# Expert turns of the mixture-of-experts rounds: order of the gate and up matmuls, the first gather, and the host layout of the expert weights

A Trainium2 kernel in raw Bass, reviewed for correctness before it was run.

## The reference

~~~python
import math
import jax, jax.numpy as jnp
from jax import lax
import numpy as np
D_MODEL = 1024
BATCH = 1
SEQ = 128
DEPTH = 2
DEC_BATCH = 1
DEC_SEQ = 128
PAST_LEN = 128
GRID_W = 64
EPS = 1e-6
MIN_GATE = 1e-30
ROPE_BASE = 10000.0
Q_BLOCK = 128
H_DA = 8
DA_QK = 32
DA_V = 64
H_RET = 4
RET_DK = 64
RET_DV = 64
RET_CHUNK = 64
H_HG = 4
HG_DK = 64
HG_DV = 64
HG_CHUNK = 16
D_DA_QK = H_DA * 2 * DA_QK
D_DA_V = H_DA * DA_V
D_RET_QK = H_RET * RET_DK
D_RET_V = H_RET * RET_DV
D_HG_K = H_HG * HG_DK
D_HG_V = H_HG * HG_DV
IN_SPLITS = (D_DA_QK, D_DA_QK, D_DA_V,
             D_RET_QK, D_RET_QK, D_RET_V, D_RET_V,
             D_HG_K, D_HG_K, D_HG_K, D_HG_V, D_HG_V)
D_IN = 2 * D_DA_QK + D_DA_V + 2 * D_RET_QK + 2 * D_RET_V + 3 * D_HG_K + 2 * D_HG_V
D_MIX = D_DA_V + D_RET_V + D_HG_V
N_EXPERTS = 16
N_GROUPS = 4
EXPERTS_PER_GROUP = 4
TOP_K = 2
D_EXPERT = 512
MASKED_SCORE = -2.0
kernel_name = "hybrid_diffusion_prefix_step"
def rmsnorm(x, w):
    xf = x.astype(jnp.float32)
    y = xf * lax.rsqrt(jnp.mean(xf * xf, axis=-1, keepdims=True) + EPS)
    return (y * w.astype(jnp.float32)).astype(x.dtype)
def _split_columns(h):
    parts, start = [], 0
    for size in IN_SPLITS:
        parts.append(h[..., start:start + size])
        start += size
    return parts
def rope_tables(n_tokens):
    rows = n_tokens // GRID_W
    pos_r = jnp.repeat(jnp.arange(rows, dtype=jnp.float32), GRID_W)
    pos_c = jnp.tile(jnp.arange(GRID_W, dtype=jnp.float32), rows)
    n_freq = DA_QK // 4
    inv = ROPE_BASE ** (-jnp.arange(n_freq, dtype=jnp.float32) / n_freq)
    ang = jnp.concatenate([pos_r[:, None] * inv, pos_c[:, None] * inv], axis=-1)
    return jnp.cos(ang), jnp.sin(ang)
def apply_rope(x, cos, sin):
    xp = x.reshape(*x.shape[:-1], DA_QK // 2, 2)
    x1, x2 = xp[..., 0], xp[..., 1]
    c = cos[None, :, None, None, :].astype(x.dtype)
    s = sin[None, :, None, None, :].astype(x.dtype)
    return jnp.stack([x1 * c - x2 * s, x1 * s + x2 * c], axis=-1).reshape(x.shape)
def diff_attention(q, k, v, lam):
    B, Lq = q.shape[0], q.shape[1]
    nb = Lq // Q_BLOCK
    qb = q.reshape(B, nb, Q_BLOCK, *q.shape[2:]).swapaxes(0, 1)
    scale = DA_QK ** -0.5
    def block(qblk):
        s = jnp.einsum('bqhrd,bkhrd->brhqk', qblk, k, preferred_element_type=jnp.float32) * scale
        p = jax.nn.softmax(s, axis=-1)
        w = (p[:, 0] - lam * p[:, 1]).astype(v.dtype)
        return jnp.einsum('bhqk,bkhd->bqhd', w, v)
    out = lax.map(block, qb)
    return out.swapaxes(0, 1).reshape(B, Lq, *v.shape[2:])
def chunk_recurrence(q, k, v, log_a, s0, chunk):
    f32 = jnp.float32
    B, H, L, _ = q.shape
    n = L // chunk
    rs = lambda t: t.astype(f32).reshape(B, H, n, chunk, t.shape[-1])
    q, k, v, la = rs(q), rs(k), rs(v), rs(log_a)
    b = jnp.cumsum(la, axis=-2)
    b_end = b[..., -1:, :]
    mask = jnp.tril(jnp.ones((chunk, chunk), dtype=bool))[:, :, None]
    diff = b[..., :, None, :] - b[..., None, :, :]
    decay = jnp.where(mask, jnp.exp(jnp.minimum(diff, 0.0)), 0.0)
    if la.shape[-1] == 1:
        scores = jnp.einsum('bhncd,bhnsd->bhncs', q, k) * decay[..., 0]
    else:
        scores = jnp.einsum('bhncd,bhnsd,bhncsd->bhncs', q, k, decay)
    o_intra = jnp.einsum('bhncs,bhnse->bhnce', scores, v)
    kv = jnp.einsum('bhncd,bhnce->bhnde', k * jnp.exp(b_end - b), v)
    a_chunk = jnp.exp(b_end[..., 0, :])
    def step(S, inp):
        a_c, kv_c = inp
        return a_c[..., :, None] * S + kv_c, S
    s_fin, s_prev = lax.scan(step, s0.astype(f32),
                             (jnp.moveaxis(a_chunk, 2, 0), jnp.moveaxis(kv, 2, 0)))
    s_prev = jnp.moveaxis(s_prev, 0, 2)
    o_inter = jnp.einsum('bhncd,bhnde->bhnce', q * jnp.exp(b), s_prev)
    return (o_intra + o_inter).reshape(B, H, L, v.shape[-1]), s_fin
def bidir_recurrence(q, k_f, k_b, v, la_f, la_b, s0_f, s0_b, chunk):
    flip = lambda t: jnp.flip(t, axis=2)
    o_f, s_f = chunk_recurrence(q, k_f, v, la_f, s0_f, chunk)
    o_b, s_b = chunk_recurrence(flip(q), flip(k_b), flip(v), flip(la_b), s0_b, chunk)
    return o_f + flip(o_b), s_f, s_b
def token_mixers(hn, l, p, ctx):
    f32 = jnp.float32
    B, L, _ = hn.shape
    proj = jnp.einsum('bld,de->ble', hn, p['w_in'][l])
    (da_q, da_k, da_v, r_q, r_k, r_v, r_g, g_q, g_ff, g_fb, g_i, g_g) = _split_columns(proj)
    lam_init = 0.8 - 0.6 * math.exp(-0.3 * l)
    lp = p['da_lambda'][l].astype(f32)
    lam = jnp.exp(jnp.sum(lp[0] * lp[1])) - jnp.exp(jnp.sum(lp[2] * lp[3])) + lam_init
    q = rmsnorm(da_q.reshape(B, L, H_DA, 2, DA_QK), p['da_qnorm'][l])
    k = rmsnorm(da_k.reshape(B, L, H_DA, 2, DA_QK), p['da_knorm'][l])
    v = da_v.reshape(B, L, H_DA, DA_V)
    if ctx is None:
        o_da = diff_attention(q, k, v, lam)
        s_ret0 = jnp.zeros((B, 2, H_RET, RET_DK, RET_DV), f32)
        s_hg0 = jnp.zeros((B, 2, H_HG, HG_DK, HG_DV), f32)
    else:
        ctx_k, ctx_v, s_ret0, s_hg0 = ctx
        cos, sin = rope_tables(L)
        q = apply_rope(q, cos, sin)
        k_lat = apply_rope(k, cos, sin)
        o_da = diff_attention(q, jnp.concatenate([k_lat, ctx_k.astype(k_lat.dtype)], axis=1),
                              jnp.concatenate([v, ctx_v.astype(v.dtype)], axis=1), lam)
    o_da = rmsnorm(o_da, p['da_subln'][l]) * (1.0 - lam_init)
    to_heads = lambda t, h, d: t.reshape(B, L, h, d).transpose(0, 2, 1, 3)
    rq = to_heads(r_q, H_RET, RET_DK)
    rk = to_heads(r_k, H_RET, RET_DK) * (RET_DK ** -0.5)
    rv = to_heads(r_v, H_RET, RET_DV)
    log_gamma = -jnp.exp(p['ret_decay'][l].astype(f32))
    la = lambda g: jnp.broadcast_to(g[None, :, None, None], (B, H_RET, L, 1))
    o_ret, sr_f, sr_b = bidir_recurrence(rq, rk, rk, rv, la(log_gamma[0]), la(log_gamma[1]),
                                         s_ret0[:, 0], s_ret0[:, 1], RET_CHUNK)
    o_ret = o_ret.transpose(0, 2, 1, 3).astype(hn.dtype)
    o_ret = rmsnorm(o_ret, p['ret_norm'][l]) * jax.nn.silu(r_g.reshape(B, L, H_RET, RET_DV))
    p_lb = jax.nn.softmax(p['hg_lb'].astype(f32), axis=0)
    lb = (jnp.cumsum(p_lb, axis=0) - p_lb[0])[l].reshape(H_HG, 1, HG_DK)
    hq = to_heads(jax.nn.silu(g_q), H_HG, HG_DK)
    zf = to_heads(g_ff, H_HG, HG_DK).astype(f32)
    zb = to_heads(g_fb, H_HG, HG_DK).astype(f32)
    log_f = lambda z: jnp.log(jnp.maximum(lb + (1.0 - lb) * jax.nn.sigmoid(z), MIN_GATE))
    one_minus_f = lambda z: (1.0 - lb) * jax.nn.sigmoid(-z)
    hv = to_heads(g_i, H_HG, HG_DV)
    o_hg, sh_f, sh_b = bidir_recurrence(hq, one_minus_f(zf), one_minus_f(zb), hv, log_f(zf), log_f(zb),
                                        s_hg0[:, 0], s_hg0[:, 1], HG_CHUNK)
    o_hg = o_hg.transpose(0, 2, 1, 3).astype(hn.dtype)
    o_hg = rmsnorm(o_hg, p['hg_norm'][l]) * jax.nn.silu(g_g.reshape(B, L, H_HG, HG_DV))
    mixed = jnp.concatenate([o_da.reshape(B, L, D_DA_V), o_ret.reshape(B, L, D_RET_V),
                             o_hg.reshape(B, L, D_HG_V)], axis=-1)
    out = jnp.einsum('blm,md->bld', mixed, p['w_out'][l])
    if ctx is None:
        return out, (k, v, jnp.stack([sr_f, sr_b], axis=1), jnp.stack([sh_f, sh_b], axis=1))
    return out, None
def moe(h, l, p):
    f32 = jnp.float32
    B, L, _ = h.shape
    scores = jax.nn.sigmoid(jnp.einsum('bld,de->ble', h, p['w_router'], preferred_element_type=f32))
    sel = scores + p['router_bias'].astype(f32)
    group_score = jnp.sum(lax.top_k(sel.reshape(B, L, N_GROUPS, EXPERTS_PER_GROUP), TOP_K)[0], axis=-1)
    best_group = jnp.argmax(group_score, axis=-1)
    in_group = best_group[..., None] == jnp.arange(N_GROUPS)
    masked = jnp.where(jnp.repeat(in_group, EXPERTS_PER_GROUP, axis=-1), sel, MASKED_SCORE)
    _, idx = lax.top_k(masked, TOP_K)
    w = jnp.take_along_axis(scores, idx, axis=-1)
    w = w / jnp.sum(w, axis=-1, keepdims=True)
    gate = jnp.sum(jax.nn.one_hot(idx, N_EXPERTS, dtype=f32) * w[..., None], axis=-2)
    hg = jnp.einsum('bld,edf->blef', h, p['w_gate'][l])
    hu = jnp.einsum('bld,edf->blef', h, p['w_up'][l])
    act = jax.nn.silu(hg) * hu
    return jnp.einsum('blef,ble,efd->bld', act, gate.astype(act.dtype), p['w_down'][l])
def layer(x, cond, l, p, ctx):
    mod = jnp.einsum('...d,de->...e', jax.nn.silu(cond), p['w_ada'][l]) + p['b_ada'][l]
    mod = mod.reshape(-1, 1, 6 * D_MODEL)
    sh1, sc1, g1, sh2, sc2, g2 = jnp.split(mod, 6, axis=-1)
    hn = rmsnorm(x, p['norm_mix'][l]) * (1.0 + sc1) + sh1
    mix, ctx_tensors = token_mixers(hn, l, p, ctx)
    x = x + g1 * mix
    hn = rmsnorm(x, p['norm_ffn'][l]) * (1.0 + sc2) + sh2
    x = x + g2 * moe(hn, l, p)
    return x, ctx_tensors
def setup_inputs(seed: int = 0) -> dict:
    key = jax.random.key(seed)
    ks = jax.random.split(key, 32)
    nrm = lambda k, shape, s=1.0: s * jax.random.normal(k, shape, jnp.float32)
    ret_base = -(5.0 + jnp.arange(H_RET, dtype=jnp.float32)) * math.log(2.0)
    return {
        "x_prompt": nrm(ks[0], (BATCH, SEQ, D_MODEL)),
        "x_sample": nrm(ks[1], (DEC_BATCH, DEC_SEQ, D_MODEL)),
        "cache_k": nrm(ks[2], (DEC_BATCH, DEPTH, PAST_LEN, H_DA, 2, DA_QK)),
        "cache_v": nrm(ks[3], (DEC_BATCH, DEPTH, PAST_LEN, H_DA, DA_V)),
        "state_ret": nrm(ks[4], (DEC_BATCH, DEPTH, 2, H_RET, RET_DK, RET_DV), 0.5),
        "state_hgrn": nrm(ks[5], (DEC_BATCH, DEPTH, 2, H_HG, HG_DK, HG_DV), 0.5),
        "c": nrm(ks[6], (DEC_BATCH, D_MODEL)),
        "c_ctx": nrm(ks[7], (D_MODEL,)),
        "w_in": nrm(ks[8], (DEPTH, D_MODEL, D_IN), D_MODEL ** -0.5),
        "w_out": nrm(ks[9], (DEPTH, D_MIX, D_MODEL), D_MIX ** -0.5),
        "w_ada": nrm(ks[10], (DEPTH, D_MODEL, 6 * D_MODEL), 0.5 * D_MODEL ** -0.5),
        "b_ada": nrm(ks[11], (DEPTH, 6 * D_MODEL), 0.01),
        "norm_mix": 1.0 + nrm(ks[12], (DEPTH, D_MODEL), 0.01),
        "norm_ffn": 1.0 + nrm(ks[13], (DEPTH, D_MODEL), 0.01),
        "da_qnorm": 1.0 + nrm(ks[14], (DEPTH, DA_QK), 0.01),
        "da_knorm": 1.0 + nrm(ks[15], (DEPTH, DA_QK), 0.01),
        "da_lambda": nrm(ks[16], (DEPTH, 4, DA_QK), 0.1),
        "da_subln": 1.0 + nrm(ks[17], (DEPTH, DA_V), 0.01),
        "ret_decay": ret_base + nrm(ks[18], (DEPTH, 2, H_RET), 0.1),
        "ret_norm": 1.0 + nrm(ks[19], (DEPTH, RET_DV), 0.01),
        "hg_lb": nrm(ks[20], (DEPTH, D_HG_K), 0.1),
        "hg_norm": 1.0 + nrm(ks[21], (DEPTH, HG_DV), 0.01),
        "w_router": nrm(ks[22], (D_MODEL, N_EXPERTS), D_MODEL ** -0.5),
        "router_bias": nrm(ks[23], (N_EXPERTS,), 0.01),
        "w_gate": nrm(ks[24], (DEPTH, N_EXPERTS, D_MODEL, D_EXPERT), D_MODEL ** -0.5),
        "w_up": nrm(ks[25], (DEPTH, N_EXPERTS, D_MODEL, D_EXPERT), D_MODEL ** -0.5),
        "w_down": nrm(ks[26], (DEPTH, N_EXPERTS, D_EXPERT, D_MODEL), D_EXPERT ** -0.5),
    }
def reference(x_prompt, x_sample, cache_k, cache_v, state_ret, state_hgrn, c, c_ctx,
              w_in, w_out, w_ada, b_ada, norm_mix, norm_ffn, da_qnorm, da_knorm, da_lambda,
              da_subln, ret_decay, ret_norm, hg_lb, hg_norm, w_router, router_bias,
              w_gate, w_up, w_down):
    p = dict(w_in=w_in, w_out=w_out, w_ada=w_ada, b_ada=b_ada, norm_mix=norm_mix,
             norm_ffn=norm_ffn, da_qnorm=da_qnorm, da_knorm=da_knorm, da_lambda=da_lambda,
             da_subln=da_subln, ret_decay=ret_decay, ret_norm=ret_norm, hg_lb=hg_lb,
             hg_norm=hg_norm, w_router=w_router, router_bias=router_bias,
             w_gate=w_gate, w_up=w_up, w_down=w_down)
    x = x_prompt
    ks_, vs_, srs_, shs_ = [], [], [], []
    for l in range(DEPTH):
        x, (k_l, v_l, sr_l, sh_l) = layer(x, c_ctx, l, p, None)
        ks_.append(k_l)
        vs_.append(v_l)
        srs_.append(sr_l)
        shs_.append(sh_l)
    y_prompt = x
    new_cache_k = jnp.stack(ks_, axis=1)
    new_cache_v = jnp.stack(vs_, axis=1)
    new_state_ret = jnp.stack(srs_, axis=1)
    new_state_hgrn = jnp.stack(shs_, axis=1)
    x = x_sample
    for l in range(DEPTH):
        x, _ = layer(x, c, l, p, (cache_k[:, l], cache_v[:, l], state_ret[:, l], state_hgrn[:, l]))
    y_sample = x
    return (y_prompt, y_sample, new_cache_k, new_cache_v, new_state_ret, new_state_hgrn)
_drawn_inputs = setup_inputs
def setup_inputs(seed=0):
    import zlib
    import numpy as np
    out = dict(_drawn_inputs(seed))
    spreads = {}
    factors = {'state_hgrn': 4.72,
     'norm_mix': 2.701,
     'da_qnorm': 4.52,
     'da_knorm': 14.134,
     'da_subln': 32.592,
     'ret_norm': 31.296,
     'hg_norm': 26.56,
     'cache_k': 8.0,
     'norm_ffn': 4.935,
     'router_bias': 3.422}
    for name, (base, spread) in spreads.items():
        noise = np.random.default_rng([zlib.crc32(name.encode()), seed]).standard_normal(out[name].shape)
        drawn = base * np.exp(spread * noise) if base else spread * noise
        out[name] = __import__('jax').numpy.asarray(drawn.astype(out[name].dtype))
    for name, factor in factors.items():
        out[name] = (out[name] * factor).astype(out[name].dtype)
    return out
~~~

## The kernel before

This version passed the check below.

Parts that the change does not touch are left out, as marked.

~~~python
import itertools
import math
from contextlib import ExitStack
import numpy as np
import concourse.bass as bass
from concourse import mybir
from concourse.alu_op_type import AluOpType as ALU
P = 128
D = 1024
KC = D // P
L = 2
NG = 2
D_IN = 3840
NH, DQ, DV = 8, 32, 64
HR, DR = 4, 64
NE, DE = 16, 512
KE = DE // P
SLOTS = 64
EPS = 1e-6
NLV = 7
N_ROW = 392
RING = 8
N_SLOTS = 13
HOME = {"eP": 8, "wT": 9, "qc": 10, "ra": 11, "kd": 12}
TURN_ORDER = ((10, 2, 3, 4, 5, 11, 12, 6, 7, 0, 1),
              (10, 4, 5, 6, 7, 11, 12, 0, 1, 2, 3))
KEPT = ("e0", "kc", "es", "wT", "e1", "hn", "xy", "fa")
TURN_LOADS = 12
KEPT_AT = 3
KH = KC // 2
BLK = 512
FAR = 1024.0
IN_BLOCKS = (("f", 2816, 512), ("q", 2560, 256), ("a", 0, 512), ("b", 512, 512),
             ("i", 3328, 512), ("r", 1536, 512), ("v", 1024, 512), ("s", 2048, 512))
IN_AT = {name: sum(n for _, _, n in IN_BLOCKS[:i]) for i, (name, _, _) in enumerate(IN_BLOCKS)}
ADA_BEHIND = ((0, 2, 3, 3, 4, 4, 4, 4), (0, 0, 3, 3, 3, 2, 0, 0))
AT_CHANGE = 5
FIRST_SLOT = (0, 2)
T_Q, T_K, T_V, T_RV, T_RG, T_GI, T_GG = 0, 512, 1024, 1536, 1792, 2048, 2304
T_OF = {"a": T_Q, "b": T_K, "v": T_V, "s": T_RV, "i": T_GI}
N_TOK = 2560
LN_LOW = 2.0 ** -60
GRID_W = 64
def host_constants():
# ... lines 45 to 62 left out
    ang = np.concatenate([np.repeat(np.arange(rows), GRID_W)[:, None] * inv, np.tile(np.arange(GRID_W), rows)[:, None] * inv], -1)
# ... lines 64 to 67 left out
    c["over"] = np.tile(np.array([[-1.0] + [float(i * SLOTS) for i in range(1, NG * P // SLOTS)]]), (P, 1))
    c["slot"] = np.tile(np.arange(SLOTS)[None], (P, 1))
    c["token"] = np.tile(np.arange(NG * P)[None] - FAR, (P, 1))
    c["rank4"] = np.tile(np.arange(4, 0, -1)[None], (P, 1))
    li = [0.8 - 0.6 * math.exp(-0.3 * l) for l in range(L)]
    c["lami"] = np.tile(np.array([[a, 1.0 - a] for a in li]).reshape(1, -1), (P, 1))
# ... lines 74 to 101 left out
TURNS = NE // 2
SPREAD_FROM = TURNS // 2
SECTIONS = [f"{w}{l}" for l in range(L) for w in "LTA"] + ["end"]
class Counts:
# ... lines 106 to 127 left out
    def last_value(self):
        return self.value(*self.last)
    def claim(self, b):
        where, n = self.led.made(f"bank{b}_claim")
        t = self.led.totals
# ... lines 133 to 153 left out
def build(nc, io, known, final=False):
    f32 = mybir.dt.float32
    AF = mybir.ActivationFunctionType
    AX = mybir.AxisListType.X
# ... lines 158 to 161 left out
    with ExitStack() as ctx:
        sems = {}
        def S(name):
            if name not in sems:
                sems[name] = ctx.enter_context(nc.semaphore(name))
            return sems[name]
        def sb(name, *shape):
            return ctx.enter_context(nc.sbuf_tensor(name, [P, *shape], f32))
        ps = ctx.enter_context(nc.psum_tensor("ps", [P, 8, BLK], f32))
# ... lines 171 to 177 left out
        C = {}
# ... lines 179 to 213 left out
        X, Y = xy[:, 0], xy[:, 1]
        fa = sb("fa", 2 * HR * NG * P)
        F = fa[:, 0:HR * NG * P].rearrange("p (h t) -> p h t", h=HR)
        A = fa[:, HR * NG * P:2 * HR * NG * P].rearrange("p (g h t) -> p g h t", g=NG, h=HR)
# ... lines 218 to 230 left out
        roundsi = ctx.enter_context(nc.sbuf_tensor("roundsi", [P, L + 1], mybir.dt.int32))
        blocksi = ctx.enter_context(nc.sbuf_tensor("blocksi", [P, L + 1], mybir.dt.int32))
        rowno = [ctx.enter_context(nc.sbuf_tensor(f"rowno{i}", [P, 1], mybir.dt.int32)) for i in range(2)]
        rownof = sb("rownof", 1)
        rt = sb("rt", 14, NG, NE)
        bestno = ctx.enter_context(nc.sbuf_tensor("bestno", [P, NG, 8], mybir.dt.uint32))
# ... lines 237 to 283 left out
        ADA = {"x": (0, 1), "g": (2, 5), "y": (3, 4)}
        EARLY = [(0, "x", k) for k in range(KC)]
        IN_CHANGE = [(1, "g", k) for k in range(AT_CHANGE)]
        LATER = [[(0, "g", k) for k in range(KC)] + [(0, "y", k) for k in range(KC)] + [(1, "x", k) for k in range(KC)],
# ... lines 288 to 295 left out
        def _(sp):
# ... lines 297 to 301 left out
            def load(dst_cols, src, s=None):
# ... lines 303 to 307 left out
                for w in SECTIONS:
                    t[(f"slot{s}_used", w)] = t.get((f"slot{s}_load", w), 0)
                sp.wait_ge(S(f"slot{s}_used"), c.value(f"slot{s}_used", where, n - 1))
                sp.dma_start(dst_cols(s), src).then_inc(S(f"slot{s}_loaded"), 16)
            def load_ada(l, what, k):
                wide = lambda s: ring[:, s:s + 1].rearrange("p o k n -> p o (k n)").rearrange("p o (v n) -> p o v n", v=2)
                a, b = ADA[what]
                load(wide, w_ada[:, one(l), k, a:b + 1:b - a])
            for l in range(L):
# ... lines 317 to 329 left out
                def keep(home, *labels):
                    for label in labels:
                        sp.wait_ge(c.of(*label), c.at(*label))
                        sp.sem_inc(S("homes_seen"), 1)
                    sp.dma_start(kept[home], experts[KEPT.index(home), KEPT_AT]).then_inc(S(f"{home}_kept"), 16)
                if l == 0:
                    for step in EARLY:
                        load_ada(*step)
                steps = iter(LATER[l])
                if l:
                    for home in ("wT", "e1"):
                        sp.wait_ge(S(f"{home}_spent"), c.cum[l])
                        sp.sem_inc(S("homes_seen"), 1)
                for (name, col, n), behind in zip(IN_BLOCKS, ADA_BEHIND[l]):
# ... lines 344 to 372 left out
                with sp.Fori(TURNS * c.cum[l] + 1 if l else 1, until) as r:
                    nth = sp.snap(r % TURNS)
                    for at, s in enumerate(TURN_ORDER[l]):
                        sp.wait_ge(S(f"slot{s}_used"), led.value(f"slot{s}_used", f"T{l}", 0, c.cum, 0) + r)
                        sp.dma_start(flat_slot(s), experts[bass.ds(nth, 1), load_of(at)].rearrange("i p m -> p (i m)")).then_inc(S(f"slot{s}_loaded"), 16)
                    sp.wait_ge(S("blocks"), l + 2)
                    sp.reg_load(until, blocksi[0:1, one(l + 1)])
# ... lines 380 to 382 left out
        def _(pe):
# ... lines 384 to 386 left out
            def mm(*a, **k):
                ins = nc.tensor.matmul(*a, **k)
                return ins
            def pay(ins):
                if owed:
                    s = owed.pop(0)
                    ins.then_inc(S(f"{s}_spent" if s in KEPT else f"slot{s}_used"), 1)
                return ins
            def slot(s=None):
                if s is None:
                    s = n_slots[0] % RING
                    n_slots[0] += 1
                pe.wait_ge(S(f"slot{s}_loaded"), c.loads(s))
                return s
            def sweep(out, lhs, rhs, n, free_group=False):
# ... lines 402 to 406 left out
            def step_pattern(i, d):
                return C["tri"][:, (2 * i + d) * P:(2 * i + d + 1) * P]
            def bank_of_transposes(label, sources, b=None):
                if b is None:
                    b = (0, 3)[n_tr[0] % 2]
                    n_tr[0] += 1
                pe.wait_ge(S(f"bank{b}_free"), c.claim(b))
                for i, src in enumerate(sources):
                    last = nc.tensor.transpose(ps[:, b, i * P:(i + 1) * P], src, C["ident"][:])
                    if i < len(sources) - 1:
                        pay(last)
                last.then_inc(c.fills(b, *label), 1)
            def transposed(stage, rows, g, banks=(None, None)):
                pe.wait_ge(c.of(rows, g), c.at(rows, g))
                xv = xs[:, g].rearrange("p (k q) -> p k q", k=KC)
                for h in range(2):
# ... lines 423 to 426 left out
            def claim_for_norm():
                b = (0, 3)[n_tr[0] % 2]
                n_tr[0] += 1
                pe.wait_ge(S(f"bank{b}_free"), c.claim(b))
                return b
            def normalized_group(stage, factors, g, ahead=None, first=None):
                xv = xs[:, g].rearrange("p (k q) -> p k q", k=KC)
                for h in range(2):
# ... lines 435 to 450 left out
            def ada_step(l, what, k):
                b = 1
                if k == 0:
                    pe.wait_ge(S(f"bank{b}_free"), c.claim(b))
                s = slot()
                cols = ring[:, s].rearrange("p k n -> p (k n)")
# ... lines 457 to 468 left out
            for l in range(L):
# ... lines 470 to 472 left out
                def modulation_by_feature(l, norm, b=0):
                    pe.wait_ge(c.of("modX", l, norm), c.at("modX", l, norm))
                    pe.wait_ge(S(f"bank{b}_free"), c.claim(b))
                    for k in range(KH):
                        last = nc.tensor.transpose(ps[:, b, k * P:(k + 1) * P], modX[:, k * P:(k + 1) * P], C["ident"][:])
# ... lines 478 to 502 left out
                def next_bank():
                    b = next(turn_of_banks)
                    pe.wait_ge(S(f"bank{b}_free"), c.claim(b))
                    return b
                def by_head(name, p, ss):
# ... lines 508 to 590 left out
                def diagonal(g):
                    pe.wait_ge(c.of("hq"), c.at("hq"))
                    b = 4 + 2 * g
                    pe.wait_ge(S(f"bank{b}_free"), c.claim(b))
                    for h in range(HR):
                        last = mm(ps[:, b, h * P:(h + 1) * P], X[:, h, tok(g)], Y[:, h, tok(g)], start=True, stop=True)
                    last.then_inc(c.fills(b, "hD", g), 1)
                def level(g, lv):
                    b = 4 + 2 * g
                    for r in range(2):
                        pe.wait_ge(S(f"bank{b + r}_free"), c.claim(b + r))
                    pe.wait_ge(c.of("hX", g, lv), c.at("hX", g, lv))
                    pe.wait_ge(c.of("hY", g, lv), c.at("hY", g, lv))
# ... lines 604 to 628 left out
                def end_state(i, name, vals, b=2):
                    pe.wait_ge(S(f"bank{b}_free"), c.claim(b))
                    pe.wait_ge(c.of(name + "kdS"), c.at(name + "kdS"))
                    for h in range(HR):
# ... lines 633 to 638 left out
                def da_scores(g, p):
                    nk, nm = 1 + g, 4 // (1 + g)
                    for j in range(4):
                        pe.wait_ge(S(f"bank{4 + j}_free"), c.claim(4 + j))
                    pe.wait_ge(c.of("qT", g), c.at("qT", g))
                    pe.wait_ge(c.of("kT", g), c.at("kT", g))
# ... lines 645 to 654 left out
                def da_weights(g, p):
                    s, n = eslot(g, p), (1 + g) * P
                    pe.wait_ge(c.of("wP", g, p), c.at("wP", g, p))
                    for i in range(2):
                        srcs = [eP[:, s, 2 * hd * n + i * P:2 * hd * n + (i + 1) * P] if g else eP[:, s, 2 * (4 * i + hd) * n:(2 * (4 * i + hd) + 1) * n] for hd in range(4)]
                        bank_of_transposes(("wPT", g, p, i), srcs, next(turn_of_banks))
                def da_values(g, p):
                    s, n = eslot(g, p), 8 // (1 + g)
                    pe.wait_ge(c.of("projS", "v", g), c.at("projS", "v", g))
                    b = next_bank()
                    for i in range(2):
                        if c.of("wT", g, p, i) is not S(f"bank{b}_free"):
                            pe.wait_ge(c.of("wT", g, p, i), c.at("wT", g, p, i))
                    for hd in range(n):
# ... lines 669 to 673 left out
                def ret_scores(g):
                    for hl in range(2):
                        pe.wait_ge(S(f"bank{4 + 2 * g + hl}_free"), c.claim(4 + 2 * g + hl))
                    pe.wait_ge(c.of("projS", "r", 0), c.at("projS", "r", 0))
                    pe.wait_ge(c.of("projS", "r", 1), c.at("projS", "r", 1))
# ... lines 679 to 698 left out
                def open_block(name):
                    blocks[name] = [slot(RING), slot(RING + 1)] if name == "f" else [slot(), slot()]
                    return blocks[name]
                def ada_behind(name):
# ... lines 703 to 757 left out
                hg_values(1)
                bank_of_transposes(("ctxkT", 1), [ctxk[:, m * P:(m + 1) * P] for m in range(4)], next(turn_of_banks))
                ss = open_block("v")
                b = by_token("v", 0, 0, ss)
# ... lines 762 to 779 left out
                da_weights(1, 1)
                bank_of_transposes(("rkd",), [rkT[:, hp, tok(0)] for hp in range(2)], next(turn_of_banks))
                b = by_token("s", 1, 0, ss)
                ret_values(0)
# ... lines 784 to 789 left out
                def out_of(n, g, between=None):
                    ss = out_slots[n // 2]
                    b = 4 + 2 * (n % 2) + g
                    pe.wait_ge(S(f"bank{b}_free"), c.claim(b))
                    for k in range(KC):
                        if k == KH and between is not None:
                            between()
                        last = mm(ps[:, b, 0:256], hnT[:, k, tok(g)], by_k(ss[k // KH], BLK)[:, k % KH, 256 * (n % 2):256 * (n % 2 + 1)], start=(k == 0), stop=(k == KC - 1))
                        if k < KC - 1:
                            pay(last)
                    last.then_inc(c.fills(b, "out", n, g), 1)
                    if g and n % 2:
                        owed.extend(ss)
                out_slots = [[slot(), slot()]]
                copied_group("mix", 0)
                out_of(0, 0)
                out_of(1, 0)
                transposed("mix", "mixed", 1)
                end_state(0, "r", T_RV)
                out_slots.append([slot(), slot()])
                out_of(2, 0)
                out_of(3, 0)
# ... lines 812 to 814 left out
                normalized_group("hn2", "xn2", 0)
                pe.wait_ge(S("bank1_free"), c.claim(1))
                pe.wait_ge(c.of("router_sums"), c.at("router_sums"))
                mm(ps[:, 1, 0:NE], C["ones"][:], router_sums, start=True, stop=True).then_inc(c.fills(1, "router_shift"), 1)
                out_of(2, 1)
                xk = x[:, 1].rearrange("p (k q) -> p k q", k=KC)
                def first_columns():
                    pe.wait_ge(c.of("x1_begun", 1), c.at("x1_begun", 1))
                    bank_of_transposes(("xcol", 0), [xk[:, k, :] for k in range(0, 4)])
                    bank_of_transposes(("xcol", 1), [xk[:, k, :] for k in range(4, 6)])
                out_of(3, 1, first_columns)
                pe.wait_ge(S("bank2_free"), c.claim(2))
                copied_group("hn2", 0)
                sweep(ps[:, 2, 0:NE], lambda k: hnT[:, k, tok(0)], lambda k: wrt[:, k, :], KC).then_inc(c.fills(2, "router", 0), 1)
                pe.wait_ge(c.of("x1", 1), c.at("x1", 1))
                bank_of_transposes(("xcol", 2), [xk[:, k, :] for k in range(6, 8)])
                pe.wait_ge(c.of("router_scaled"), c.at("router_scaled"))
                pe.wait_ge(S("bank1_free"), c.claim(1))
                for k in range(KC):
                    if k in (0, 4, 6):
# ... lines 835 to 838 left out
                for b in range(4, 8):
                    pe.wait_ge(S(f"bank{b}_free"), c.claim(b))
                    mm(ps[:, b, :], zeros[:, 0:P], zeros[:, 0:BLK], start=True, stop=False, skip_group_check=True)
                def row_bank(g, h, b=None):
                    bank_of_transposes(("rows", g, h), [hnT[:, 4 * h + k, g * P:(g + 1) * P] for k in range(4)], b)
                for h in range(2):
                    row_bank(0, h, 2 - h)
                for b in range(4, 8):
                    mm(ps[:, b, :], zeros[:, 0:P], zeros[:, 0:BLK], start=False, stop=False, skip_group_check=True)
                copied_group("hn2", 1)
                for h in range(2):
                    row_bank(1, h)
                if l + 1 < L:
                    modulation_by_feature(l + 1, 0, 3)
                pe.wait_ge(S("bank2_free"), c.claim(2))
                pe.wait_ge(c.of("picks", 0), c.at("picks", 0))
                picked = rt[:, 13]
                mm(ps[:, 2, 0:NG * NE], step_pattern(1, 1), picked.rearrange("p g e -> p (g e)"), start=True, stop=False, skip_group_check=True)
                mm(ps[:, 2, NE:2 * NE], C["ones"][:], picked[:, 0], start=False, stop=True, skip_group_check=True).then_inc(c.fills(2, "ahead"), 1)
                pe.wait_ge(S("bank1_free"), c.claim(1))
                for g in range(NG):
                    last = mm(ps[:, 1, 0:NE], C["ones"][:], picked[:, g], start=(g == 0), stop=(g == 1))
                last.then_inc(c.fills(1, "counts"), 1)
                for g in range(NG):
                    for h in range(2):
                        pe.wait_ge(c.of("rowsS", g, h), c.at("rowsS", g, h))
                pe.wait_ge(S("bank0_free"), c.claim(0))
                mm(ps[:, 0, :], zeros[:, 0:P], zeros[:, 0:BLK], start=True, stop=True).then_inc(c.fills(0, "idle"), 1)
                mm(ps[:, 0, :], zeros[:, 0:P], zeros[:, 0:BLK], start=True, stop=True).then_inc(S("bank0_free"), 1)
                until = pe.alloc_register(f"rounds_until{l}")
                with pe.Fori(c.cum[l], until) as r:
                    c.t = r
                    led.where = f"T{l}"
                    led.found[((led.where, 0), "seat", 0)] = ("seat", led.where, 0)
                    def gather():
                        led.turn = 0
                        pe.wait_ge(c.of("seat", 0), c.at("seat", 0))
                        for half in range(2):
                            pe.wait_ge(S(f"bank{half}_free"), c.claim(half))
                            for k in range(KH):
                                for g in range(NG):
                                    last = mm(ps[:, half, k * P:(k + 1) * P], rows[:, g, KH * half + k, :], seat[:, g, :], start=(g == 0), stop=(g == 1))
                                    if not (k == KH - 1 and g):
                                        pay(last)
                            last.then_inc(c.fills(half, "xT", half), 1)
                    def scatter(t, h, groups=range(NG)):
                        led.turn = t
                        pe.wait_ge(c.of("seatTs"), c.at("seatTs"))
                        pe.wait_ge(c.of("ys", h), c.at("ys", h))
                        for g in groups:
                            pay(mm(ps[:, 4 + 2 * g + h, :], seatT[t % 3][:, g, :], ys[:, h, :], start=False, stop=False, skip_group_check=True))
                    def turn_slot(t, at):
                        if at != KEPT_AT:
                            return slot(TURN_ORDER[l][at if at < KEPT_AT else at - 1])
                        pe.wait_ge(S(f"{KEPT[t]}_kept"), 16 * (l + 1))
                        return KEPT[t]
                    def gathered_half(t, half):
                        led.turn = t
                        pe.wait_ge(c.of("gathered"), c.at("gathered"))
                        bank_of_transposes(("xT", half), [gathered_rows[t % 2][:, KH * half + k, :] for k in range(KH)], half)
                    def seats_turned(t, b, at=0):
                        led.turn = t
                        pe.wait_ge(c.of("seatG", 0), c.at("seatG", 0))
                        bank_of_transposes(("seatT",), [seatG[:, g, :] for g in range(NG)], b)
                    def gates_to_all(g):
                        for h in range(2):
                            pe.wait_ge(S(f"bank{h}_free"), c.claim(h))
                        for h in range(2):
                            strip = slice(32 * (2 + h), 32 * (2 + h) + 32)
                            row = 32 * (2 + h) + g
                            for part_ in range(2):
                                sl = slice(256 * part_, 256 * (part_ + 1))
                                last = mm(ps[:, h, sl], C["ident"][strip, row:row + 1].broadcast_to([32, P]), modG[strip, sl], start=True, stop=True)
                                if not part_:
                                    pay(last)
                            last.then_inc(c.fills(h, "gate2P", g, h), 1)
                    pe.wait_ge(c.of("bias"), c.at("bias"))
                    gather()
                    for t in range(TURNS):
                        led.turn = t
                        for i in range(2):
                            pe.wait_ge(S(f"bank{2 + i}_free"), c.claim(2 + i))
                            for half in range(2):
                                if not t and not i and half:
                                    led.turn = 1
                                    pe.wait_ge(c.of("seatG", 0), c.at("seatG", 0))
                                    bank_of_transposes(("seatT",), [a[:, g, :] for a in (seatG, picked_token) for g in range(NG)], 1)
                                    led.turn = t
                                pair = [turn_slot(t, 4 * i + 2 * half + e) for e in range(2)]
                                pe.wait_ge(c.of("xTs", half), c.at("xTs", half))
                                for k in range(KH):
                                    for e, s in enumerate(pair):
                                        last = mm(ps[64 * e:64 * e + 64, 2 + i, :], xT[:, KH * half + k, 64 * e:64 * e + 64], by_k(s, BLK)[:, k, :], start=(half == 0 and k == 0), stop=(half == 1 and k == KH - 1), skip_group_check=True)
                                        if k == KH - 1 and not (half and e):
                                            last.then_inc(S(f"slot{s}_used"), 1)
                                        elif not (half and e and k == KH - 1):
                                            pay(last)
                            owed.append(pair[1])
                            last.then_inc(c.fills(2 + i, "gu", i), 1)
                            if t >= SPREAD_FROM:
                                scatter(t - 1, i, range(NG - i))
                                led.turn = t
                        if 0 < t < SPREAD_FROM:
                            scatter(t - 1, 0)
                        led.turn = t
                        pe.wait_ge(c.of("act"), c.at("act"))
                        bank_of_transposes(("actT",), [act[:, k * P:(k + 1) * P] for k in range(KE)], 0)
                        if t:
                            scatter(t - 1, 1, (1,) if t >= SPREAD_FROM else range(NG))
                        if t + 2 < TURNS:
                            seats_turned(t + 2, 1)
                        led.turn = t
                        pe.wait_ge(c.of("actTs"), c.at("actTs"))
                        for h in range(2):
                            pe.wait_ge(S(f"bank{2 + h}_free"), c.claim(2 + h))
                        for half in range(2):
                            if half and t + 1 < TURNS:
                                for part_ in range(2):
                                    gathered_half(t + 1, part_)
                                led.turn = t
                            elif half:
                                gates_to_all(0)
                            pair = [turn_slot(t, 8 + 2 * half + e) for e in range(2)]
                            rows_of = [place(s).rearrange("p (k n) -> p k n", k=KE // 2) for s in pair]
                            for h in range(2):
                                for k in range(KE // 2):
                                    for e, s in enumerate(pair):
                                        kk = KE // 2 * half + k
                                        last = mm(ps[64 * e:64 * e + 64, 2 + h, :], actT[:, kk, 64 * e:64 * e + 64], rows_of[e][:, k, h * BLK:(h + 1) * BLK], start=(kk == 0), stop=(kk == KE - 1), skip_group_check=True)
                                        if h and k == KE // 2 - 1 and not (half and e):
                                            last.then_inc(S(f"slot{s}_used"), 1)
                                        elif not (half and e and k == KE // 2 - 1):
                                            pay(last)
                                if half:
                                    last.then_inc(c.fills(2 + h, "yP", h), 1)
                            if half:
                                owed.append(pair[1])
                    gates_to_all(1)
                    pe.wait_ge(S("rounds"), l + 2)
                    pe.reg_load(until, roundsi[0:1, one(l + 1)])
                    pe.wait_ge(c.of("seatTs"), c.at("seatTs"))
                    for g in range(NG):
                        for h in range(2):
                            pe.wait_ge(c.of("ys", h), c.at("ys", h))
                            last = mm(ps[:, 4 + 2 * g + h, :], seatT[t % 3][:, g, :], ys[:, h, :], start=False, stop=True, skip_group_check=True)
                            last.then_inc(c.makes(f"round_sums{2 * g + h}", 0), 1)
                c.cum[l + 1] = count_of_rounds(pe, l + 1)
                led.where = f"A{l}"
                for b in range(4, 8):
                    pe.sem_inc(c.fills(b, "y", b - 4), 1)
            assert not owed
        @block.vector
        def _(dve):
# ... lines 992 to 1016 left out
            for l in range(L):
# ... lines 1018 to 1105 left out
                def gates(p):
                    E, R = e2[:, p], F[:, 2 * p:2 * p + 2, :].rearrange("p h t -> p (h t)")
# ... lines 1108 to 1123 left out
                def queries():
                    E = e2[:, 0]
# ... lines 1126 to 1437 left out
                with dve.Fori(c.cum[l], c.cum[l + 1]) as r:
# ... lines 1439 to 1449 left out
                    gated_seats(0, seatG, "seatG", 0)
                    dve.wait_ge(c.of("seatT"), c.at("seatT"))
                    both = ps[:, c.bank("seatT")]
                    row_numbers(1, both[:, NG * P:2 * NG * P])
                    led.turn = 0
                    st(v.tensor_copy(seatT[0], by_group(both[:, 0:NG * P])), "seatTs")
                    led.turn = 1
                    v.tensor_copy(seatT[1], by_group(both[:, NG * P:2 * NG * P])).then_inc(c.freed(("seatT",), "seatTs"), 1)
                    dve.wait_ge(S(c.last[0]), c.last_value())
                    for t in range(TURNS):
# ... lines 1460 to 1469 left out
                        st(v.reciprocal(ge, ge))
                        tt(gs, ps[:, 2], ge, ALU.mult).then_inc(c.freed(("gu", 0)), 1)
                        dve.wait_ge(S(c.last[0]), c.last_value())
                        dve.wait_ge(c.of("gu", 1), c.at("gu", 1))
                        tt(act, ps[:, 3], gs, ALU.mult).then_inc(c.freed(("gu", 1), "act"), 1)
                        dve.wait_ge(S(c.last[0]), c.last_value())
                        if t + 2 < TURNS:
                            led.turn = t + 2
                            dve.wait_ge(c.of("seatT"), c.at("seatT"))
                            row_numbers(t + 2, ps[:, 1, 0:NG * P])
                            v.tensor_copy(seatT[(t + 2) % 3], by_group(ps[:, 1, 0:NG * P])).then_inc(c.freed(("seatT",), "seatTs"), 1)
                            dve.wait_ge(S(c.last[0]), c.last_value())
                            led.turn = t
# ... lines 1483 to 1505 left out
        def _(acte):
# ... lines 1507 to 1533 left out
            for l in range(L):
# ... lines 1535 to 1722 left out
                for g in range(NG):
                    for h in range(2):
                        evac(("rows", g, h), xs[:, g, h * BLK:(h + 1) * BLK], "rowsS", g, h)
                acte.wait_ge(S("rounds"), l + 2)
                c.cum[l + 1] = count_of_rounds(acte, l + 1)
                with acte.Fori(c.cum[l], c.cum[l + 1]) as r:
# ... lines 1729 to 1735 left out
                    gathered(0)
                    for t in range(TURNS):
                        led.turn = t
                        acte.wait_ge(c.of("gu", 0), c.at("gu", 0))
                        st(ex_(ge, ps[:, 2], -1.0), "gexp")
                        evac(("actT",), None, "actTs", fn=lambda src: nc.scalar.copy(actT, src.rearrange("p (k s) -> p k s", k=KE)))
                        if t + 1 < TURNS:
                            gathered(t + 1)
                            led.turn = t
# ... lines 1745 to 1764 left out
        def _(pool):
# ... lines 1766 to 1781 left out
            def rows_of_turns(l):
# ... lines 1783 to 1794 left out
                with pool.Fori(c.cum[l], c.cum[l + 1]) as r:
                    c.t = r
                    led.where = f"T{l}"
                    for t in range(1, TURNS):
                        led.turn = t
                        pool.wait_ge(c.of("rowno"), c.at("rowno"))
# ... lines 1801 to 1815 left out
            for l in range(L):
# ... lines 1817 to 1820 left out
                led.where = f"L{l}"
                loads = [(rowp, ap["rows"][one(l)].broadcast_to([P, N_ROW])), (ctx_, ap["ctx"][l]), (s0h[:], ap["s0h"][l])]
                for i in range(2):
                    q = slice(64 * i, 64 * i + 64)
                    loads += [(s0r[q, d].rearrange("p (hp hl) e -> p hl hp e", hl=2)[:, i], ap["s0r"][l, q, d]) for d in range(2)]
                pool.wait_ge(c.of("projP", "f", 0), c.at("projP", "f", 0))
                if l:
                    for home in ("kc", "es"):
                        pool.wait_ge(S(f"{home}_spent"), c.cum[l])
                        pool.sem_inc(S("homes_free"), 1)
                else:
# ... lines 1832 to 1873 left out
            second_residual(L - 1)
    return dict(led.count), dict(led.found)
_INS = ["x_prompt", "x_sample", "w_in", "w_out", "w_ada", "b_ada", "w_experts"]
def packed(inputs, consts):
    by_part = lambda a: np.asarray(a).reshape(P, -1)
    feature = lambda a: np.asarray(a).reshape(L, KC, P).transpose(2, 0, 1)
    bada = np.asarray(inputs["b_ada"]).reshape(L, 6, KC, P)
    lb = np.asarray(inputs["hg_lb"]).reshape(L, HR, DR).transpose(2, 0, 1)
    packs = {"begin": ("ident",)}
    packs["later"] = tuple(n for n in consts if n not in packs["begin"])
    out = {"cond": np.concatenate([by_part(inputs["c_ctx"]), by_part(inputs["c"])], 1)}
    out["mods"] = np.concatenate([np.stack([feature(inputs["norm_mix"]), feature(inputs["norm_ffn"])], 2).reshape(P, -1),
                                  bada[:, (0, 1, 3, 4)].transpose(3, 0, 1, 2).reshape(P, -1),
                                  np.concatenate([lb, lb], 0).reshape(P, -1), np.zeros((P, L * (KC - HR)), np.float32)], 1)
    for n, names in packs.items():
        out[n] = np.concatenate([consts[i] for i in names], 1)
    flat = lambda n: np.asarray(inputs[n]).reshape(L, -1)
    out["rows"] = np.concatenate([flat(n) for n in ("da_qnorm", "da_knorm", "da_lambda", "da_subln", "ret_norm", "hg_norm", "ret_decay")], 1)
    out["ctx"] = np.stack([np.asarray(inputs[n])[0].reshape(L, P, BLK) for n in ("cache_k", "cache_v")], 2)
    out["s0h"] = np.asarray(inputs["state_hgrn"])[0].transpose(0, 1, 3, 2, 4).reshape(L, P, HR, DR)
    ret = np.asarray(inputs["state_ret"])[0].reshape(L, 2, HR // 2, 2, DR, DR)
    out["s0r"] = ret.transpose(0, 3, 4, 1, 2, 5).reshape(L, P, 2, HR // 2, DR)
    return {n: np.ascontiguousarray(a, dtype=np.float32) for n, a in out.items()}, packs
def laid_out(inputs):
    halves = lambda a, k: a.reshape(*a.shape[:-2], 2, k, P, a.shape[-1]).swapaxes(-3, -2)
    w_in = np.asarray(inputs["w_in"])
    out = {"w_in": np.concatenate([halves(w_in[:, :, col:col + n], KH).reshape(L, -1) for _, col, n in IN_BLOCKS], 1)}
    w_out = np.asarray(inputs["w_out"]).reshape(L, D, 2, BLK).transpose(0, 2, 1, 3)
    out["w_out"] = halves(w_out, KH).reshape(L, 2, 2, P, KH * BLK)
    by_turn = lambda n, k: halves(np.asarray(inputs[n]), k).reshape(L, TURNS, 2, 2, P, 4 * BLK).swapaxes(2, 3)
    out["w_experts"] = np.stack([by_turn("w_gate", KH), by_turn("w_up", KH), by_turn("w_down", KE // 2)], 2).reshape(L, TURNS * TURN_LOADS, P, 4 * BLK)
    return {n: np.ascontiguousarray(a, dtype=np.float32) for n, a in out.items()}
_OUTS = [("o_yp", (1, P, D)), ("o_ys", (1, P, D)), ("o_k", (1, L, P, NH, 2, DQ)), ("o_v", (1, L, P, NH, DV)),
         ("o_ret", (1, L, 2, HR, DR, DR)), ("o_hg", (1, L, 2, HR, DR, DR))]
def kernel(**inputs):
    import concourse.bacc as bacc
    from concourse.bass_utils import run_bass_kernel_spmd
    weights = laid_out(inputs)
    arrays = {"in_" + n: weights[n] if n in weights else np.ascontiguousarray(inputs[n]) for n in _INS}
    consts = host_constants()
    consts["wrt"] = np.ascontiguousarray(np.asarray(inputs["w_router"]).reshape(KC, P, NE).transpose(1, 0, 2).reshape(P, KC * NE))
    consts["rbias"] = np.tile(np.asarray(inputs["router_bias"]).reshape(1, NE), (P, 1))
    small, packs = packed(inputs, consts)
    arrays.update({"in_" + n: a for n, a in small.items()})
    names = list(_INS) + list(small)
    known = None
    for nth in range(3):
        nc = bacc.Bacc("TRN2", target_bir_lowering=False, num_devices=1, dynamic_dma_scratch_size=2048)
        dram = {n: nc.dram_tensor(n, a.shape, mybir.dt.from_np(a.dtype), kind="ExternalInput").ap() for n, a in arrays.items()}
        outs = {n: nc.dram_tensor("out_" + n, shape, mybir.dt.float32, kind="ExternalOutput").ap() for n, shape in _OUTS}
        aps = {n: dram["in_" + n] for n in names}
        aps.update(outs)
        for l in range(L):
            aps[f"token_rows{l}"] = nc.dram_tensor(f"token_rows{l}", (NG * P, D), mybir.dt.float32, kind="Internal").ap()
        aps["gates"] = nc.dram_tensor("gates", (L, NG, D), mybir.dt.float32, kind="Internal").ap()
        io = {"ap": aps, "consts": consts, "packs": packs, "widths": {n: small[n].shape[1] for n in packs}}
        known = build(nc, io, known, nth == 2)
    r = run_bass_kernel_spmd(nc, [arrays], core_ids=[0])
    return tuple(r.results[0]["out_" + n] for n, _ in _OUTS)
~~~

## The change

Each turn now runs the gate and up projections over the first half of the features, then both over the second half, so the first pass needs only half of the transposed activations. In turn 0 the second half of the gather is split around the first gate matmuls, to keep TensorE busy while the first half is copied out of PSUM. The seat transposes of turns 0 and 1 move to bank 0. The host stacks the expert weights in the new order, and the kept load at position 3 is released directly by its last matmul.

~~~diff
--- before.py
+++ after.py
@@ -869,18 +869,18 @@
                 with pe.Fori(c.cum[l], until) as r:
                     c.t = r
                     led.where = f"T{l}"
                     led.found[((led.where, 0), "seat", 0)] = ("seat", led.where, 0)
-                    def gather():
+                    def gather(half, tiles):
                         led.turn = 0
-                        pe.wait_ge(c.of("seat", 0), c.at("seat", 0))
-                        for half in range(2):
+                        if not tiles[0]:
                             pe.wait_ge(S(f"bank{half}_free"), c.claim(half))
-                            for k in range(KH):
-                                for g in range(NG):
-                                    last = mm(ps[:, half, k * P:(k + 1) * P], rows[:, g, KH * half + k, :], seat[:, g, :], start=(g == 0), stop=(g == 1))
-                                    if not (k == KH - 1 and g):
-                                        pay(last)
+                        for k in tiles:
+                            for g in range(NG):
+                                last = mm(ps[:, half, k * P:(k + 1) * P], rows[:, g, KH * half + k, :], seat[:, g, :], start=(g == 0), stop=(g == 1))
+                                if not (k == KH - 1 and g):
+                                    pay(last)
+                        if k == KH - 1:
                             last.then_inc(c.fills(half, "xT", half), 1)
                     def scatter(t, h, groups=range(NG)):
                         led.turn = t
                         pe.wait_ge(c.of("seatTs"), c.at("seatTs"))
@@ -912,32 +912,37 @@
                                 if not part_:
                                     pay(last)
                             last.then_inc(c.fills(h, "gate2P", g, h), 1)
                     pe.wait_ge(c.of("bias"), c.at("bias"))
-                    gather()
+                    pe.wait_ge(c.of("seat", 0), c.at("seat", 0))
+                    gather(0, range(KH))
+                    gather(1, range(KH // 2))
                     for t in range(TURNS):
                         led.turn = t
-                        for i in range(2):
-                            pe.wait_ge(S(f"bank{2 + i}_free"), c.claim(2 + i))
-                            for half in range(2):
-                                if not t and not i and half:
+                        for half in range(2):
+                            for i in range(2):
+                                if not half:
+                                    pe.wait_ge(S(f"bank{2 + i}_free"), c.claim(2 + i))
+                                if not t and not half and i:
+                                    gather(1, range(KH // 2, KH))
                                     led.turn = 1
                                     pe.wait_ge(c.of("seatG", 0), c.at("seatG", 0))
-                                    bank_of_transposes(("seatT",), [a[:, g, :] for a in (seatG, picked_token) for g in range(NG)], 1)
+                                    bank_of_transposes(("seatT",), [a[:, g, :] for a in (seatG, picked_token) for g in range(NG)], 0)
                                     led.turn = t
-                                pair = [turn_slot(t, 4 * i + 2 * half + e) for e in range(2)]
+                                pair = [turn_slot(t, 4 * half + 2 * i + e) for e in range(2)]
                                 pe.wait_ge(c.of("xTs", half), c.at("xTs", half))
                                 for k in range(KH):
                                     for e, s in enumerate(pair):
                                         last = mm(ps[64 * e:64 * e + 64, 2 + i, :], xT[:, KH * half + k, 64 * e:64 * e + 64], by_k(s, BLK)[:, k, :], start=(half == 0 and k == 0), stop=(half == 1 and k == KH - 1), skip_group_check=True)
                                         if k == KH - 1 and not (half and e):
-                                            last.then_inc(S(f"slot{s}_used"), 1)
+                                            last.then_inc(S(f"slot{s}_used" if s not in KEPT else f"{s}_spent"), 1)
                                         elif not (half and e and k == KH - 1):
                                             pay(last)
-                            owed.append(pair[1])
-                            last.then_inc(c.fills(2 + i, "gu", i), 1)
+                                if half:
+                                    owed.append(pair[1])
+                                    last.then_inc(c.fills(2 + i, "gu", i), 1)
                             if t >= SPREAD_FROM:
-                                scatter(t - 1, i, range(NG - i))
+                                scatter(t - 1, half, range(NG - half))
                                 led.turn = t
                         if 0 < t < SPREAD_FROM:
                             scatter(t - 1, 0)
                         led.turn = t
@@ -1900,9 +1905,11 @@
     out = {"w_in": np.concatenate([halves(w_in[:, :, col:col + n], KH).reshape(L, -1) for _, col, n in IN_BLOCKS], 1)}
     w_out = np.asarray(inputs["w_out"]).reshape(L, D, 2, BLK).transpose(0, 2, 1, 3)
     out["w_out"] = halves(w_out, KH).reshape(L, 2, 2, P, KH * BLK)
     by_turn = lambda n, k: halves(np.asarray(inputs[n]), k).reshape(L, TURNS, 2, 2, P, 4 * BLK).swapaxes(2, 3)
-    out["w_experts"] = np.stack([by_turn("w_gate", KH), by_turn("w_up", KH), by_turn("w_down", KE // 2)], 2).reshape(L, TURNS * TURN_LOADS, P, 4 * BLK)
+    first = np.stack([by_turn("w_gate", KH), by_turn("w_up", KH)], 3).reshape(L, TURNS, 8, P, 4 * BLK)
+    down = by_turn("w_down", KE // 2).reshape(L, TURNS, 4, P, 4 * BLK)
+    out["w_experts"] = np.concatenate([first, down], 2).reshape(L, TURNS * TURN_LOADS, P, 4 * BLK)
     return {n: np.ascontiguousarray(a, dtype=np.float32) for n, a in out.items()}
 _OUTS = [("o_yp", (1, P, D)), ("o_ys", (1, P, D)), ("o_k", (1, L, P, NH, 2, DQ)), ("o_v", (1, L, P, NH, DV)),
          ("o_ret", (1, L, 2, HR, DR, DR)), ("o_hg", (1, L, 2, HR, DR, DR))]
 def kernel(**inputs):
~~~

## The check

The check is the build for the chip, then a run in the instruction-level simulator with its race detector on. The run must end, and the outputs must be finite and agree with the reference within bounds. The ways it can end:

A. it passes
B. a data race: two accesses to the same memory (SBUF, PSUM or DRAM) that nothing orders, a PSUM bank conflict among them
C. a semaphore race: a wait that different increments can meet, or an increment or clear that is not ordered with a wait and can change what the wait sees
D. deadlock or hang: instructions wait on each other for ever, whether the build finds the cycle, the simulator stops, or the run times out
E. NaN or inf turns up in an output or on the way
F. wrong values: finite, but they differ from the reference by more than the check allows
G. a read of memory that was never written or still holds another tile's data, or an access out of bounds
H. the build refuses the kernel: no space, an operand or instruction that the hardware rules do not allow, or a check of the builder such as low-precision accumulation
I. the chip stops the program with an error

## The review, before the run

**Weight layout.** `by_turn` gives `(L, TURNS, half, e, P, 2048)`. Stacking gate and up at axis 3 gives `(half, i, e)`, so the flat index is `4*half + 2*i + e`, as in `turn_slot(t, 4 * half + 2 * i + e)`. The down loads stay at 8 to 11. TensorE still takes positions 0 to 11 in ascending order, the order in which SyncE loads all of them but the kept position 3. Position 3 is now up, half 0, e=1; `experts[KEPT.index(home), KEPT_AT]` loads that same position.

**Releases of slots and homes.** At half 0, positions 0, 1 and 2 increment `slot{s}_used` on their last matmul. Position 3 is a string from `KEPT` and increments `{s}_spent` on its own last reader. It is not added to `owed`, because the append is now under `if half`. At half 1, positions 4 and 6 increment directly, and 5 and 7 go to `owed`. Position 5 is paid by the first matmul of the up pass; position 7 by a scatter or by the `actT` transposes. That is one release per load and one `_spent` per home per round. No matmul gets two increments: the `gu` fill sits on the half-1, e=1, last-k matmul, which skips both other branches.

**Banks 2 and 3.** Each is claimed once per turn under `if not half`, before its first write. `start` is set only at half 0, k 0, and the open sums lie in separate banks. The Trainium skill's PSUM page says a first matmul clears bits only in its own bank and quadrants, so alternating the banks keeps both sums. `gu` 0 is signalled after its half-1 pass, and bank 2 is read while TensorE writes bank 3.

**Earlier claim of bank 3.** It now precedes the completion of `gu` 0. A cycle would need the copy of `yP` 1 from turn t-1 to wait for `gu` 0 of turn t. That copy is in left-out lines. In later trips, turn 0 is safe, since the closing scatter has waited for both `ys`. For other turns, an evacuation at the end of the same turn is the natural reading.

**Banks 0 and 1 in turn 0.** Bank 0 now goes xT 0, seatT, actT, xT 0 of turn 1. Bank 1 goes xT 1, seatT of turn 2, xT 1 of turn 1. Every use claims first. VectorE finds the moved bank by `c.bank("seatT")` and frees it by label. The fixed `ps[:, 1, 0:NG * P]` belongs to `seats_turned(t + 2, 1)`, which has not moved. Releases of `bank0_free` alternate between ScalarE and VectorE, each behind the next claim and fill, as bank 1's did before.

**Split gather.** Bank 1 is claimed when `tiles[0]` is 0 and filled when the last k is 3. Nothing reads it in between. TensorE needs only `xTs` 0 for the gate's half-0 pass, and a fill of xT 0 already stands. The rest of the gather still precedes the `seatT` transposes, so anything ordered behind `seatT` still sees a finished gather.

**Reuse of xT, ys and seatT.** Turn t+1's transposes come after all gate and up matmuls of turn t. All scatters of t-1 precede `seats_turned(t + 2, 1)`, which guards `seatT[(t + 2) % 3]`. They also precede the matmuls that fill the next `yP`.

**Least trusted place.** The wait on `("seat", 0)` moved out of `gather` and now runs before `led.turn = 0`. In layer 1 the previous turn number could linger, while the explicit entry is keyed `(led.where, 0)`. The wait on `"bias"` already ran in that state in the passing version. Layer sections also reuse labels across engines without setting the turn. So the ledger probably resets the turn or resolves it otherwise, but its code is left out. A miss would stop the build or give a weak wait.

**Numerics.** Each sum still adds half 0 then half 1, k ascending, so the values are unchanged.

A 0.81, B 0.03, C 0.03, D 0.05, E 0.01, F 0.02, G 0.01, H 0.04, I 0.00

Forecast: A

## The result

The version deadlocked.

~~~text
DeadlockException: Deadlock detected!
simulate(): machine quiescent with 7 timeline(s) still parked — deadlock:
  core 0 I-7049: parked on SemWait { wait: SyncWait { sync_type: semaphore, id: 132, ant_name: Some("bank0_full"), wait_mode: sem_ge_reg, wait_value: None, wait_reg: Some("DVE_tmp_7046") }, receive_overhead_ns: 7 }
  core 0 I-7051: parked on DeviceAcquire { device: Engine { engine: DVE, component: WAIT_STAGE }, role: OTHER, parts: DeviceParts { mask: 65535, mode: 0 } }
  core 0 I-8548: parked on SemWait { wait: SyncWait { sync_type: semaphore, id: 132, ant_name: Some("bank0_full"), wait_mode: sem_ge_reg, wait_value: None, wait_reg: Some("Activation_tmp_8545") }, receive_overhead_ns: 8 }
  core 0 I-8550: parked on DeviceAcquire { device: Engine { engine: Activation, component: WAIT_STAGE }, role: OTHER, parts: DeviceParts { mask: 65535, mode: 0 } }
  core 0 I-9176: parked on SemWait { wait: SyncWait { sync_type: semaphore, id: 236, ant_name: Some("rowno"), wait_mode: sem_ge_reg, wait_value: None, wait_reg: Some("Pool_tmp_9173") }, receive_overhead_ns: 8 }
  core 0 I-9263: parked on SemWait { wait: SyncWait { sync_type: semaphore, id: 110, ant_name: Some("slot10_used"), wait_mode: sem_ge_reg, wait_value: None, wait_reg: Some("SP_tmp_491") }, receive_overhead_ns: 0 }
  core 0 I-9287: parked on SemWait { wait: SyncWait { sync_type: semaphore, id: 178, ant_name: Some("seat"), wait_mode: sem_ge_reg, wait_value: None, wait_reg: Some("PE_tmp_3866") }, receive_overhead_ns: 12 }
  Core 0: DVE waits for PE, PE waits for DVE.
  The program has branches, so an instruction said to be still to come may never run.
  Core 0: DVE is stuck at I-7049 (TensorScalarPtr, kernel.py:1450): bank0_full (Sem132) is 61 and must be >= 63. PE I-3881 (Matmult, kernel.py:388) would add 1, but comes 8 instructions after I-9287, where PE is stuck; 18 more instructions would add to it.
  Core 0: PE is stuck at I-9287 (FusedRegOps, just before kernel.py:388): seat (Sem178) is 6 and must be >= 8. DVE I-7442 (TensorTensor, kernel.py:1420) would add 1, but comes 194 instructions after I-7049, where DVE is stuck; 1 more instruction would add to it.
  Core 0: PL is stuck at I-9176 (EventSemaphore, just before kernel.py:1807): rowno (Sem236) is 7 and must be >= 8. DVE I-7057 (TensorScalarPtr, kernel.py:1452) would add 1, but comes 4 instructions after I-7049, where DVE is stuck; 6 more instructions would add to it.
[cut]
~~~

## The repair

A later version passed the same check. Against the failing version:

~~~diff
--- before.py
+++ after.py
@@ -907,18 +907,19 @@
                             strip = slice(32 * (2 + h), 32 * (2 + h) + 32)
                             row = 32 * (2 + h) + g
                             for part_ in range(2):
                                 sl = slice(256 * part_, 256 * (part_ + 1))
                                 last = mm(ps[:, h, sl], C["ident"][strip, row:row + 1].broadcast_to([32, P]), modG[strip, sl], start=True, stop=True)
                                 if not part_:
                                     pay(last)
                             last.then_inc(c.fills(h, "gate2P", g, h), 1)
                     pe.wait_ge(c.of("bias"), c.at("bias"))
+                    led.turn = 0
                     pe.wait_ge(c.of("seat", 0), c.at("seat", 0))
                     gather(0, range(KH))
                     gather(1, range(KH // 2))
                     for t in range(TURNS):
                         led.turn = t
                         for half in range(2):
                             for i in range(2):
                                 if not half:
                                     pe.wait_ge(S(f"bank{2 + i}_free"), c.claim(2 + i))
~~~

## Why

**The fault.** The ledger resolves `c.of("seat", 0)` and `c.at("seat", 0)` under the current section and turn. The entry for the first gather is stored for turn 0 only: `led.found[((led.where, 0), "seat", 0)] = ("seat", led.where, 0)`.

In the passing version `gather()` set `led.turn = 0` and then waited. The change moved the wait in front of the first call of `gather`, while the assignment stayed inside `gather(half, tiles)`. The wait is therefore built under whatever turn was set last.

**Which layer and round.** The `rowno` numbers place the stop. `row_numbers` is called for turn 1 and for turns 2 to 7, so seven times per round. The tool agrees: I-7057 adds 1 and six more instructions add to it. `rowno` is 7, so exactly one round was finished.

If the stop were in layer 0, layer 1's seven calls would still be to come as well, but the tool counts six more after I-7057. The stop is therefore most likely in layer 1's first round. On TensorE, layer 0's unrolled loop ends with `led.turn = t` at t = 7, and no printed line resets it before layer 1's wait.

**The value.** The tool reports `seat` at 6 and a required 8. On VectorE, I-7442 and one more instruction would add to it, and 6 + 2 = 8. So TensorE asks at the top of the round for increments that VectorE makes later. The turn-0 entry carries the number 0 for the section; that it would have given 6, the count already reached, is an inference that fits the passing version.

**The cycle, in code order.**
- TensorE stands at I-9287, the `seat` wait. Eight instructions later comes the matmul that fills bank 0 with `("xT", 0)`: four k times two groups in `gather(0, range(KH))`. That raises `bank0_full` from 61 to 62. The `seatT` transposes into bank 0 follow and raise it to 63.
- VectorE stands at I-7049, waiting for `bank0_full` to reach 63 before `row_numbers(1, ...)`. Its first missing `seat` increment comes 194 instructions later.

TensorE waits for VectorE's later increments, and VectorE waits for TensorE's later fill. ScalarE waits on `bank0_full` as well, the Pool engine on `rowno`, and SyncE on `slot10_used`. All three follow from this pair.

The tool's "18 more" fits one round. Bank 0 is filled once by xT 0 of turn 0, once by `seatT`, 8 times by `actT`, 7 times by the later xT 0 and twice by `gate2P`, 19 in all.

**The repair.** It adds one line, `led.turn = 0`, directly in front of `pe.wait_ge(c.of("seat", 0), c.at("seat", 0))`. The lookup then meets the turn-0 entry again, as it did before the change. This cures the fault: the wait remains and asks for the intended count.

Everything else in the change is kept by the passing version: the half-major order, the split gather, `seatT` in bank 0, the direct `_spent` release and the new weight layout. None of it caused the stop.

**Not settled.** The ledger's code is left out, so how the lookup under the stale turn arrives at 8, and not at a missing entry, is not shown.

## On a chip

The wait's target comes from the built program, and by its instruction order VectorE makes the missing increments only after a fill that TensorE issues behind that wait, so a chip would hang too; this rests on the code and the tool's message. The Trainium skill's page "Debugging Trainium Hangs" lists an unsatisfiable set of semaphore waits as a cause of hangs, ending in an execute timeout. A chip run is not shown.

## The review in hindsight

The review picked out the right place, the `("seat", 0)` wait now ahead of `led.turn = 0`, and saw that a turn number could linger in layer 1. It then closed the point with "The wait on `"bias"` already ran in that state in the passing version" and forecast A, with 0.05 on D.

That comparison proves nothing. No printed line stores an entry for `bias` under one turn, while the entry for `seat` is stored under turn 0. That "the ledger probably resets the turn or resolves it otherwise" was an assumption; printed lines show the turn left at 7 after layer 0's loop and none that resets it.

"A miss would stop the build or give a weak wait" left out the third outcome, a target that is too high. The removed `gather()` set `led.turn = 0` directly above the wait, which shows that the lookup was built under turn 0. Since VectorE needs the `seatT` fill that TensorE issues behind this wait, a target including `seat` increments that VectorE makes after its wait for that fill could only end in a deadlock.

The checks of layout, releases, banks and the split gather hold, since the passing version keeps all those lines.

## What to carry to other kernels

When wait values are looked up through mutable builder state, such as a current section or turn, moving a wait also moves it relative to the assignments of that state. List every assignment before the old and the new position, and do it for each unrolled layer, since the last layer's final value may still be set. Another wait that works under the stale state is no evidence unless its entry is keyed in the same way. A wrong lookup can ask for too much as well as too little, and a target that includes increments made later in the same round can close a cycle.
